# A change to a kernel

A Trainium2 kernel in raw Bass. Each change is traced through the code before it is run; then its result is given, and at the end why.

## The inputs

From the reference program:

~~~python
D_MODEL = 1024
BATCH = 1
SEQ = 256
DEPTH = 1
HEAD_DIM = 64
D_MIX = D_MODEL
GDN_HEADS = (D_MIX // 2) // HEAD_DIM
GDN_WIDTH = GDN_HEADS * HEAD_DIM
SWA_Q_HEADS = (D_MIX - GDN_WIDTH) // HEAD_DIM
SWA_KV_HEADS = 2
SWA_GROUP = SWA_Q_HEADS // SWA_KV_HEADS
SWA_WIDTH = SWA_Q_HEADS * HEAD_DIM
SWA_KV_WIDTH = SWA_KV_HEADS * HEAD_DIM
WINDOW = 128
CONV_WIDTH = 4
CHUNK = 64
D_FF = ((8 * D_MODEL // 3 + 255) // 256) * 256
PROJ_WIDTH = 4 * GDN_WIDTH + 2 * GDN_HEADS + SWA_WIDTH + 2 * SWA_KV_WIDTH
EPS = 1e-6
DEPTH_2 = 2
N_MIXERS = 2
N_HEADS = 16
HEAD_DIM_2 = D_MODEL // N_HEADS
CONV_WIDTH_2 = 3
BRANCHES = ((128, 1), (512, 4), (2048, 16))
NUM_BUCKETS = 32
MAX_DISTANCE = 2048
D_FF_2 = ((8 * D_MODEL // 3 + 255) // 256) * 256
NEG_INF = -1e30
_drawn_inputs = setup_inputs
def setup_inputs(seed=0):
    out = dict(first_inputs(seed))
    for name, value in second_inputs(seed + 1).items():
        if name != "x":
            out[name + "_2"] = value
    return out
def setup_inputs(seed=0):
    import zlib
    import numpy as np
    out = dict(_drawn_inputs(seed))
    spreads = {}
    factors = {'q_norm_w': 3.393, 'k_norm_w': 3.835, 'rel_bias_2': 3.025, 'sinks': 6.881}
    for name, (base, spread) in spreads.items():
        noise = np.random.default_rng([zlib.crc32(name.encode()), seed]).standard_normal(out[name].shape)
        drawn = base * np.exp(spread * noise) if base else spread * noise
        out[name] = __import__('jax').numpy.asarray(drawn.astype(out[name].dtype))
    for name, factor in factors.items():
        out[name] = (out[name] * factor).astype(out[name].dtype)
    return out
~~~

## The kernel

This version passes the check below. Parts that the changes do not touch are left out, as marked.

~~~python
from contextlib import ExitStack
import numpy as np
import concourse.bass as bass
from concourse import mybir
F32, F32R = mybir.dt.float32, mybir.dt.float32r
ALU, ACT, AX = mybir.AluOpType, mybir.ActivationFunctionType, mybir.AxisListType
P = 128
T = 256
TT = T // P
HALF = P // 2
D = 1024
KD = D // P
FF = 2816
JF = FF // 256
HD = 64
EPS = 1e-6
BIG = 1e30
BLOCK = 2048
RING = 3
PER_LEVEL = (0, 1, 0, 1, 1, 2)
OUTPUT_BLOCKS = 4
WARM_NORM1 = 6
H_SHIFT, H_ROOM = (32, 0, 32, 0, 32, 0), 96
NEXP = 6
BY_POOL = range(13, 17)
W_IN, W_OUT = 0, 11
FFN_BASE = [15, 64, 113]
CONV_BASE, CONV_OUT = 48, 60
QKV_BASE, ATT_OUT = 97, 109
N_WEIGHTS = 146
MOD_START = (0, 8, 16, 20, 24)
# ... lines 32 to 38 stand in the diff
STREAM_ORDER += list(zip([r for r in range(N_WEIGHTS + MOD_TOTAL) if r not in {q for q, _, _ in STREAM_ORDER}],
                         ["mod"] * MOD_TOTAL, range(MOD_TOTAL)))
STREAM_ORDER.sort()
GATES_LAST = {6: 8, 7: 9, 8: 10, 9: 6, 10: 7}
ROW_OF = {(kind, n): r for r, kind, n in STREAM_ORDER}
LOADS = [(kind, n, ROW_OF[kind, GATES_LAST.get(n, n) if kind == "w" else n])
         for _, kind, n in STREAM_ORDER if kind == "w" or n >= MOD_START[1]]
LOAD_AT = {(kind, n): i for i, (kind, n, _) in enumerate(LOADS)}
def weight_load(w):
    return LOAD_AT["w", w]
def mod_load(m):
    return LOAD_AT["mod", m]
def gate_block(f, j):
    return FFN_BASE[f] + max(3 * j - 1, 0)
def down_block(f, j):
    return FFN_BASE[f] + 3 * j + (4 if j < JF - 1 else 2)
def steps_of_pe():
    at, n = {}, 0
    for w in range(FFN_BASE[0]):
        n += 1
        at[w] = n
    for f, (mixer, count) in enumerate(((CONV_BASE, 16), (QKV_BASE, 16), (N_WEIGHTS, 0))):
        for j in range(JF):
            for t in range(TT):
                n += 1
                at[f, j, t] = n
            at[gate_block(f, j)] = at[gate_block(f, j) + 1] = n
            if j:
                n += 1
                at[down_block(f, j - 1)] = n
        n += 1
        at[down_block(f, JF - 1)] = n
# ... lines 71 to 78 left out
def slots():
    at = {w: w % 3 for w in range(FFN_BASE[0])}
# ... lines 81 to 90 left out
CONSTS = dict(ident=P, headsel=2, ones=1, flip=P, tri=P, future=P, levels=(NEXP + 1) * P, alibi=384)
# ... lines 92 to 94 left out
    out, at = {}, 0
# ... lines 96 to 105 left out
BIG_INDEX = {n: i for i, (n, _) in enumerate(BIG_LIST)}
def big_reads(upto, engine):
    return sum(e == engine for _, e in BIG_LIST[:upto + 1])
class Semaphores:
    def __init__(self, new):
# ... lines 111 to 129 left out
        self.mod_summed = new("mod_summed")
        self.mod_ready = new("mod_ready")
# ... lines 132 to 136 left out
        self.acc_tile_done = new("acc_tile_done")
# ... lines 138 to 151 left out
        self.x_ready = new("x_ready")
# ... lines 153 to 246 left out
def build(nc, stream, x_in, consts_in, vectors_in, gab_in, t5_onehot, t5_log, rel_bias, out):
    t5_scratch = nc.dram_tensor("t5_scratch", (16, 384), F32, kind="Internal")
    with ExitStack() as ctx:
# ... lines 250 to 266 left out
        mods = sb("mods", [P, 48])
# ... lines 268 to 281 left out
        h_hi, h_lo = normed(0)
# ... lines 283 to 289 left out
        level_mask = [consts[:, C_AT["levels"][0] + P * i:C_AT["levels"][0] + P * (i + 1)] for i in range(NEXP + 1)]
# ... lines 291 to 420 left out
        def _(sp):
            def load(i):
                if i >= RING:
                    kind, n, _ = LOADS[i - RING]
# ... lines 425 to 455 left out
        def _(pool):
            pool.memset(c_columns[:, :, :], 0.0).then_inc(s.pool_zeroed, 1)
            pool.memset(zero_r[:, :].bitcast(F32), 0.0).then_inc(s.pool_zeroed, 1)
            pool.memset(pad[:, :, 0:3], 0.0).then_inc(s.pool_zeroed, 1)
            pool.wait_ge(s.consts_loaded, 16)
            pool.tensor_copy(second_ident[:, :].rearrange("p (o n) -> p o n", o=2),
                             second_by_offset(ident.unsqueeze(1), 1)[:, 0]).then_inc(s.pool_zeroed, 1)
            pool.wait_ge(s.t5_row, 1)
            pool.dma_start(t5_scratch.ap(), t5r[:, :]).then_inc(s.t5_stored, 16)
            four = lambda b: b.rearrange("p (i c) -> p i c", i=4)
            pool.wait_ge(s.masks_loaded, 16)
            pool.wait_ge(s.head_rms, 1)
            for gi in range(4):
                rk = hs[:, 2, 16 * (gi // 2):16 * (gi // 2) + 8].rearrange("p (i two) -> p i two", two=2)[:, :, gi % 2]
                pool.wait_ge(s.d_ready, gi + 1)
                pool.tensor_tensor(four(DT[:, gi, :]), four(DT[:, gi, :]), rk.unsqueeze(2).broadcast_to([P, 4, P]),
                                   ALU.mult).then_inc(s.d_normed, 1)
            pool.wait_ge(s.t5_stored, 16)
            for gi in range(4):
                pool.wait_ge(s.big_read_dve, big_reads(BIG_INDEX[f"kk{gi}"], "dve"))
                pool.tensor_tensor(four(XT[:, gi, :]), four(AT[:, gi, :]), level_mask[0].unsqueeze(1).broadcast_to([P, 4, P]),
                                   ALU.mult).then_inc(s.x_masked, 1)
            pool.wait_ge(s.row_scaled, 1)
            for l in range(1, NEXP):
                for p in range(2):
                    if l > 1:
                        pool.wait_ge(s.p_ready, 2 * (l - 2) + p + 1)
                    below = second_by_offset(blocks_of(AT, p), l)
                    mask = second_by_offset(level_mask[l].unsqueeze(1), l).broadcast_to([P, 8, 1 << l, HALF >> l])
                    pool.tensor_tensor(below_cols[:, p, :].rearrange("p (q o n) -> p q o n", q=8, o=1 << l),
                                       below, mask, ALU.mult).then_inc(s.below_ready, 1)
            pool.wait_ge(s.lo_ready, BY_POOL[0])
            for w in BY_POOL:
# ... lines 489 to 494 stand in the diff
            pool.wait_ge(s.tables_loaded, 32)
        @block.scalar
        def _(act):
            steps = [0]
            def link(ins):
                steps[0] += 1
                ins.then_inc(s.act_step, 1)
                act.wait_ge(s.act_step, steps[0])
            act.dma_start(vec[:, :], vectors_in).then_inc(s.vectors_loaded, 16)
            act.dma_start(consts[:, 0:N_FIRST], consts_in[:, 0:N_FIRST]).then_inc(s.consts_loaded, 16)
            act.dma_start(gab_w[:, :], gab_in).then_inc(s.gab_loaded, 16)
            act.dma_start(oh, t5_onehot).then_inc(s.t5_loaded, 16)
            act.dma_start(rb[:, :], rel_bias).then_inc(s.t5_loaded, 16)
            act.dma_start(t5l, t5_log).then_inc(s.t5_loaded, 16)
            def hi(w):
                r = weight_load(w)
                act.wait_ge(raw_landed[r % RING], (r // RING + 1) * 16)
                if FORMER[w] is not None:
                    act.wait_ge(s.block_used, STEP[FORMER[w]])
                act.activation(high_of(w), raw_of(r), ACT.Copy).then_inc(s.hi_ready, 1)
            def squares(n):
                link(act.activation(root_tmp[:, :], ones, ACT.Sqrt))
                for m in range(KD):
                    if n:
                        act.wait_ge(s.x_ready, 8 * (n - 1) + m + 1)
                    elif m % 4 == 0:
                        act.wait_ge(s.x_upper_loaded if m else s.x_lower_loaded, 16)
                    act.activation(nt[:, m, :], x[:, m, :], ACT.Square).then_inc(s.squared, 1)
            def root(n):
                act.wait_ge(s.inv_ready, n + 1)
                act.activation(rms[:, :], inv[:, :], ACT.Sqrt).then_inc(s.rms_ready, 1)
                if n in (2, 4):
# ... lines 527 to 552 left out
            hi(1)
# ... lines 554 to 567 left out
            for w in range(6):
                hi(w + 2)
# ... lines 570 to 576 left out
                    feature(w - 1)
                if w == 0:
                    act.wait_ge(s.gab_product, 1)
                    act.activation(gabT, B[0][0:16, 0:T], ACT.Copy).then_inc(s.gab_copied, 1)
                if w == 2:
                    act.wait_ge(s.gate_dve, 1)
                    act.activation(gt[:, 1, :], gt[:, 0, :], ACT.Exp).then_inc(s.gate_exp, 1)
                    act.activation(gt[:, 3, :], gt[:, 2, :], ACT.Exp).then_inc(s.gate_exp, 1)
                    act.activation(gt[:, 4, 0:8], vecs("a_log"), ACT.Exp).then_inc(s.gate_exp, 1)
                    act.wait_ge(s.gate_dve, 2)
                    act.activation(gt[:, 5, :], gt[:, 7, :], ACT.Ln).then_inc(s.gate_exp, 1)
            two = lambda b: b.rearrange("p (a b) -> p a b", a=2)
            def window_queries(w):
                act.wait_ge(s.block_used, w + 1)
                act.activation(qs[:, 2 * (w - 6):2 * (w - 6) + 2, :], two(A[w % 4]), ACT.Copy).then_inc(s.proj_evac, 1)
                act.activation(head_sq[w - 2], A[w % 4], ACT.Square).then_inc(s.head_squared, 1)
            def gates(w):
                act.wait_ge(s.block_used, w + 1)
                act.activation(zT[:, 2 * (w - 9):2 * (w - 9) + 2, :], two(A[w % 4]), ACT.Copy).then_inc(s.proj_evac, 1)
            hi(8)
            feature(5)
            window_queries(6)
            act.wait_ge(s.head_inv, 1)
            act.activation(hs[:, 2, :], hs[:, 1, :], ACT.Sqrt).then_inc(s.head_rms, 1)
            hi(9)
            window_queries(7)
            act.wait_ge(s.decay_dve, 1)
            act.activation(kds[:, 1, :], kds[:, 0, :], ACT.Exp).then_inc(s.decay_act, 1)
            hi(10)
            act.wait_ge(s.block_used, 9)
            act.activation(ks[:, :], A[0][:, 0:256], ACT.Copy).then_inc(s.proj_evac, 1)
            act.activation(swa_vT, A[0][:, 256:512], ACT.Copy).then_inc(s.proj_evac, 1)
            act.activation(head_sq[6][:, 0:256], A[0][:, 0:256], ACT.Square).then_inc(s.head_squared, 1)
            act.wait_ge(s.big_ready, BIG_INDEX["eg"] + 1)
            act.activation(eg.rearrange("p a b -> p (a b)"), big("eg")[:, :], ACT.Exp).then_inc(s.big_read_act, 1)
            hi(11)
            for gi in range(4):
                act.wait_ge(s.d_shifted, gi + 1)
                act.activation(DT[:, gi, :], DT[:, gi, :], ACT.Exp).then_inc(s.d_ready, 1)
            gates(9)
            hi(12)
            act.wait_ge(s.head_inv, 2)
            act.activation(ss[:, 2, :], ss[:, 1, :], ACT.Sqrt).then_inc(s.head_rms, 1)
            act.wait_ge(s.v_transposed, 1)
            act.activation(vs[:, :, :].rearrange("p t c -> p (t c)"), A[3][:, 0:T], ACT.Copy).then_inc(s.v_ready, 1)
            gates(10)
            hi(13)
            def exps(a, sc, hhs=range(4)):
                st = soft_of(a)
                act.wait_ge(s.negmax_ready, a + 1)
                for hh in hhs:
                    for part, (c0, c1) in enumerate(((0, 256), (256, 384))):
                        act.activation(sc[:, hh, c0:c1], sc[:, hh, c0:c1], ACT.Exp,
                                       bias=st[:, 1, 2 * hh + part:2 * hh + part + 1],
                                       accum_out=st[:, 2, 2 * hh + part:2 * hh + part + 1]).then_inc(s.exp_ready, 1)
                if a < 2 and hhs[-1] == 3:
                    act.activation(st[:, 3, :], st[:, 3, :], ACT.Exp).then_inc(s.exp_ready, 1)
            def probs_copy(a, bank, pT):
                if a == 0:
                    act.wait_ge(s.row_scaled, 2)
                for hh in range(4):
                    act.wait_ge(s.ptrans_ready, 4 * a + hh + 1)
                    act.activation(pT[:, hh, :], bank[hh][:, 0:384], ACT.Copy).then_inc(s.ptrans_copied, 1)
            def pv_high(a, bank, dst):
                act.wait_ge(s.pv_ready, a + 1)
                act.activation(dst, bank.rearrange("p (a b) -> p a b", a=2), ACT.Copy).then_inc(s.pv_hi, 1)
            def compact_copy(l, p):
                act.wait_ge(s.xc_ready, 2 * (l - 1) + p + 1)
                act.activation(XC[:, p, :], B[2 + p][:, :], ACT.Copy).then_inc(s.xc_copied, 1)
            def below_copy(l, p):
                act.wait_ge(s.p_ready, 2 * (l - 1) + p + 1)
                act.activation(Pm[:, p, :], B[p][:, 0:256], ACT.Copy).then_inc(s.p_copied, 1)
            def corner_copy(p):
                act.wait_ge(s.p_ready, 2 * (NEXP - 1) + p + 1)
                act.activation(Pm6[p], B[p][HALF:P, :], ACT.Copy).then_inc(s.corner_copied, 1)
            def full_copy(n, gi, bank):
                act.wait_ge(s.xf_ready, n)
                act.activation(X[:, gi, :], bank[:, :], ACT.Copy).then_inc(s.xf_copied, 1)
            for gi in range(4):
                act.wait_ge(s.xtr_ready, gi + 1)
                act.activation(X[:, gi, :].rearrange("p (i lo hi) -> p i hi lo", lo=4, hi=32),
                               big(f"tr{gi}")[:, :].rearrange("p (i hi lo) -> p i hi lo", lo=4, hi=32), ACT.Copy).then_inc(s.x_copied, 1)
            for l in range(1, NEXP):
                for p in range(2):
                    compact_copy(l, p)
                    below_copy(l, p)
                if l == 2:
                    exps(0, sc1, range(2))
                if l == 3:
                    exps(0, sc1, range(2, 4))
                if l == 4:
                    exps(1, sc_other, range(2))
                if l == 5:
                    probs_copy(0, A, pT1)
                    exps(1, sc_other, range(2, 4))
                    pv_high(0, A[0], h_hi[:, 4:6, :])
            corner_copy(0)
            full_copy(1, 0, B[2])
            corner_copy(1)
            full_copy(2, 2, B[3])
            full_copy(3, 1, B[0])
            full_copy(4, 3, B[1])
            probs_copy(1, A, pT1)
            pv_high(1, A[0], h_hi[:, 6:8, :])
            act.wait_ge(s.u_ready, 1)
            act.activation(u0, B[0][:, :], ACT.Copy).then_inc(s.u_copied, 1)
            act.wait_ge(s.proj_evac, 6)
            act.activation(zT[:, :, :], zT[:, :, :], ACT.Silu).then_inc(s.gates_ready, 1)
            act.wait_ge(s.o0_ready, 1)
            for par in range(2):
                rows = slice(64 * par, 64 * par + 64)
                act.activation(oT[rows, :, 0:P], B[2 + par][rows, :].rearrange("p (a b) -> p a b", a=4), ACT.Copy).then_inc(s.o_copied, 1)
            act.wait_ge(s.vn_ready, 1)
            act.activation(vn, B[0][:, :], ACT.Copy).then_inc(s.vn_copied, 1)
            act.wait_ge(s.o1_ready, 1)
            for par in range(2):
                rows = slice(64 * par, 64 * par + 64)
                act.activation(oT[rows, :, P:T], B[par][rows, :].rearrange("p (a b) -> p a b", a=4), ACT.Copy).then_inc(s.o_copied, 1)
            act.wait_ge(s.o_copied, 4)
            act.activation(osq, oT, ACT.Square).then_inc(s.o_squared, 1)
            act.wait_ge(s.o_inv, 1)
            act.activation(os_[:, 2, :], os_[:, 1, :], ACT.Sqrt).then_inc(s.o_rms, 1)
            for i in range(2):
                act.wait_ge(s.o_gated, i + 1)
                act.activation(h_hi[:, 2 * i:2 * i + 2, :], oT[:, 2 * i:2 * i + 2, :], ACT.Copy).then_inc(s.o_hi_done, 1)
            hi(14)
            hi(15)
            hi(16)
            def silu(f, j, t):
                act.wait_ge(s.block_used, STEP[f, j, t])
                if f + j:
                    act.wait_ge(s.hid_ready, TT * (JF * f + j - 1) + t + 1)
                act.activation(sg[:, T * t:T * t + T], B[t][:, 0:256], ACT.Silu,
                               scale=rms[:, t:t + 1] if f else 1.0).then_inc(s.silu_ready, 1)
            def hid_high(f, j):
                act.wait_ge(s.ht_ready, JF * f + j + 1)
                act.activation(hid_parts(j)[0].rearrange("p a b -> p (a b)"), B[2][:, :], ACT.Copy).then_inc(s.hid_hi_ready, 1)
# ... lines 714 to 732 left out
            def ffn(f, following):
# ... lines 734 to 739 left out
                for j in range(JF):
                    if j:
                        hi(down_block(f, j - 1))
                    hi(gate_block(f, j + 1) if j < JF - 1 else down_block(f, j))
# ... lines 744 to 751 left out
                    if j < JF - 1:
                        hi(gate_block(f, j + 1) + 1)
                    elif following:
                        hi(following)
# ... lines 756 to 758 left out
                    if j == JF - 1 and following:
                        hi(following + 1)
                    if j:
                        hid_high(f, j)
                if following:
                    hi(following + 2)
            ffn(0, CONV_BASE)
            turn(2)
            for i in range(4):
                w = CONV_BASE + 3 * i
                if i == 0:
                    hi(w + 3)
                hi(w + 4)
                hi(w + 5)
                hi(w + 6)
                act.wait_ge(s.by_ready, i + 1)
                act.activation(o_hi[:, 2 * i:2 * i + 2, :], yb, ACT.Copy).then_inc(s.by_hi, 1)
            hi(FFN_BASE[1])
            hi(FFN_BASE[1] + 1)
# ... lines 778 to 780 left out
            for i in range(5):
                w, a = QKV_BASE + 3 * i, i + 1
                if i == 0:
                    hi(w + 3)
                if i < 4:
                    hi(w + 4)
                if i:
                    exps(a, sc2)
                if i < 4:
                    hi(w + 5)
                    hi(w + 6)
# ... lines 792 to 797 left out
            hi(FFN_BASE[2])
            hi(FFN_BASE[2] + 1)
# ... lines 800 to 812 left out
        def _(dve):
# ... lines 814 to 818 left out
            def lo(w):
                dve.wait_ge(s.hi_ready, w)
                dve.tensor_tensor(low_of(w), raw_of(weight_load(w)), high_of(w), ALU.subtract).then_inc(s.lo_ready, 1)
            def accumulate(m):
                r = mod_load(m)
                part = max(i for i in range(4) if MOD_START[i] <= m)
                k = m - MOD_START[part]
                mod_acc = mod_accs[part]
                dve.wait_ge(raw_landed[r % RING], 16 * (r // RING + 1))
                if k:
                    dve.wait_ge(s.mod_accumulated, m - MOD_START[1])
                if part < 2:
                    if k == 0:
                        dve.tensor_scalar(mod_acc, raw[:, r % RING, :], c_act[:, 0:1], None, ALU.mult).then_inc(s.mod_accumulated, 1)
                    else:
                        dve.scalar_tensor_tensor(out=mod_acc, in0=raw[:, r % RING, :], scalar=c_act[:, k:k + 1],
                                                 in1=mod_acc, op0=ALU.mult, op1=ALU.add).then_inc(s.mod_accumulated, 1)
                    return
                lower, upper = raw[:, r % RING, 0:BLOCK // 2], raw[:, r % RING, BLOCK // 2:]
                if k == 0:
                    link(dve.tensor_scalar(mod_acc, lower, c_act[:, 0:1], None, ALU.mult))
                else:
                    link(dve.scalar_tensor_tensor(out=mod_acc, in0=lower, scalar=c_act[:, 2 * k:2 * k + 1],
                                                  in1=mod_acc, op0=ALU.mult, op1=ALU.add))
                dve.scalar_tensor_tensor(out=mod_acc, in0=upper, scalar=c_act[:, 2 * k + 1:2 * k + 2],
                                         in1=mod_acc, op0=ALU.mult, op1=ALU.add).then_inc(s.mod_accumulated, 1)
            def modulation(part):
                dve.wait_ge(s.mod_summed, part)
# ... lines 847 to 854 left out
                ins.then_inc(s.mod_ready, 1)
# ... lines 856 to 862 left out
            def first_low(k):
                dve.wait_ge(s.h_hi_ready, k + 1)
                dve.tensor_tensor(h_lo[:, k, :], nt[:, k, :], h_hi[:, k, :], ALU.subtract).then_inc(s.h_lo_ready, 1)
            def first_scales(half):
# ... lines 867 to 869 left out
                dve.tensor_tensor(a1[:, c], a1[:, c], vecs("norm1")[:, c], ALU.mult).then_inc(s.mod_ready, 1)
            def first_shifts(half):
                c, at = slice(4 * half, 4 * half + 4), 484 + 8 * half
                dve.wait_ge(s.rows_summed, 2 * half + 2)
                dve.tensor_tensor(mods[:, c], STAT[:, at:at + 4], vecs("b_ada")[:, c], ALU.add).then_inc(s.mod_ready, 1)
                dve.wait_ge(s.mod_ready, 2 * half + 2)
# ... lines 876 to 890 left out
            def residual(last):
                for m in range(KD):
                    if m < KD - 2:
                        dve.wait_ge(s.acc_tile_done, m // 2 + 1)
                    else:
                        dve.wait_ge(s.block_used, last + 1)
                    dve.scalar_tensor_tensor(out=x[:, m, :], in0=acc[:, 256 * m:256 * m + 256], scalar=gate1[:, m:m + 1], in1=x[:, m, :],
                                             op0=ALU.mult, op1=ALU.add).then_inc(s.x_ready, 1)
# ... lines 899 to 924 left out
            lo(1)
# ... lines 926 to 934 left out
            for w in range(6):
# ... lines 936 to 940 left out
                lo(w + 2)
# ... lines 942 to 996 left out
            lo(8)
# ... lines 998 to 1000 left out
            lo(9)
# ... lines 1002 to 1011 left out
            lo(10)
# ... lines 1013 to 1063 left out
                for hh in hhs:
                    dve.wait_ge(s.scores_ready, 4 * a + hh + 1)
                    if a < 2:
                        head = 2 * a + hh // 2 + 4 * (hh % 2)
                        ins = dve.scalar_tensor_tensor(out=sc[:, hh, :], in0=const("alibi"), scalar=2.0 ** -(head + 1),
                                                       in1=bank[hh][:, 0:384], op0=ALU.mult, op1=ALU.add)
                    else:
                        ins = dve.tensor_tensor(sc[:, hh, :], t5[:, 4 * (a - 2) + hh, :], bank[hh][:, 0:384], ALU.add)
                    ins.then_inc(s.scores_biased, 1)
                    dve.wait_ge(s.scores_biased, 4 * a + hh + 1)
                    for part, (c0, c1) in enumerate(((0, 256), (256, 384))):
                        link(dve.tensor_reduce(st[:, 0, 2 * hh + part:2 * hh + part + 1], sc[:, hh, c0:c1], AX.X, ALU.max))
                if hhs[-1] < 3:
                    return
                if a < 2:
                    sk = sink2[:, 4 * a:4 * a + 4, :].rearrange("p h t -> p (h t)")
                    link(dve.tensor_tensor(st[:, 0, :], st[:, 0, :], sk, ALU.max))
                    link(dve.tensor_tensor(st[:, 3, :], sk, st[:, 0, :], ALU.subtract))
                dve.tensor_scalar(st[:, 1, :], st[:, 0, :], -1.0, None, ALU.mult).then_inc(s.negmax_ready, 1)
            def softmax_div(a, sc):
                st = soft_of(a)
                dve.wait_ge(s.exp_ready, 8 * (a + 1) + min(a + 1, 2))
                if a < 2:
                    link(dve.tensor_tensor(st[:, 4, :], st[:, 2, :], st[:, 3, :], ALU.add))
                    link(dve.reciprocal(st[:, 5, :], st[:, 4, :]))
                else:
                    link(dve.reciprocal(st[:, 5, :], st[:, 2, :]))
                for hh in range(4):
                    for part, (c0, c1) in enumerate(((0, 256), (256, 384))):
                        dve.tensor_scalar(sc[:, hh, c0:c1], sc[:, hh, c0:c1], st[:, 5, 2 * hh + part:2 * hh + part + 1],
                                          None, ALU.mult).then_inc(s.probs_ready, 1)
            def pv_low(a, bank, dst, high):
                dve.wait_ge(s.pv_hi, a + 1)
                dve.tensor_tensor(dst, bank.rearrange("p (a b) -> p a b", a=2), high, ALU.subtract).then_inc(s.pv_lo, 1)
            at = MOD_START[1]
            next_w = W_OUT
            softmax_max(0, A, sc1, range(2))
            for l in range(1, NEXP):
                now, then = X_of[l], X_of[l + 1]
                for p in range(2):
                    if now is not then:
                        dve.wait_ge(s.x_updated, 4 * (l - 2) + 2 * p + 2)
                        dve.tensor_copy(turned_to_next(blocks_of(then, p))[:, :, :, :, 1], turned_from(blocks_of(now, p), l)[:, :, :, :, 1])
                for p in range(2):
                    dve.wait_ge(s.qt_ready, 2 * (l - 1) + p + 1)
                    for par, q in enumerate((B[p][:, 256:512], B[2 + p][:, 0:256])):
                        old, new = blocks_of_parity(now, p, par), blocks_of_parity(then, p, par)
                        if now is then:
                            dve.tensor_tensor(new[:, :, 0:HALF], old[:, :, 0:HALF], q.rearrange("p (q c) -> p q c", q=4),
                                              ALU.subtract).then_inc(s.x_updated, 1)
                        else:
                            dve.tensor_tensor(turned_to_next(new)[:, :, :, :, 0], turned_from(old, l)[:, :, :, :, 0],
                                              q.rearrange("p (q e high) -> p q e high", q=4, high=2), ALU.subtract).then_inc(s.x_updated, 1)
                if l == 1:
                    softmax_max(0, A, sc1, range(2, 4))
                if l == 2:
                    softmax_max(1, A, sc_other, range(2))
                if l == 3:
                    softmax_max(1, A, sc_other, range(2, 4))
                if l == 4:
                    softmax_div(0, sc1)
                if l == 5:
                    pv_low(0, A[0], h_lo[:, 4:6, :], h_hi[:, 4:6, :])
                    softmax_div(1, sc_other)
                for _ in range(PER_LEVEL[l - 1]):
                    if next_w < BY_POOL[0]:
                        lo(next_w)
                        next_w += 1
                    else:
                        accumulate(at)
                        at += 1
            for p in range(2):
                dve.wait_ge(s.qt_ready, 2 * (NEXP - 1) + p + 1)
                corner = X[0:HALF, 2 * p:2 * p + 2, :].rearrange("p g (i c) -> p (g i) c", c=P)[:, :, HALF:P]
                dve.tensor_tensor(corner, corner, B[2 + p][0:HALF, :].rearrange("p (q c) -> p q c", c=HALF),
                                  ALU.subtract).then_inc(s.xt_ready, 1)
            pv_low(1, A[0], h_lo[:, 6:8, :], h_hi[:, 6:8, :])
            for _ in range(PER_LEVEL[NEXP - 1]):
                if next_w < BY_POOL[0]:
                    lo(next_w)
                    next_w += 1
                else:
                    accumulate(at)
                    at += 1
            dve.wait_ge(s.s_ready, 1)
            dve.tensor_copy(S1, B[1][:, 0:256]).then_inc(s.s_copied, 1)
            dve.wait_ge(s.r_ready, 1)
            v4 = lambda ap, par: ap.rearrange("p (i two e) -> p i two e", two=2, e=HD)[:, :, par, :]
            for par in range(2):
                dve.tensor_tensor(v4(r1, par), v4(vb[:, 1, :], par), B[par][:, 0:256].rearrange("p (i e) -> p i e", e=HD),
                                  ALU.subtract).then_inc(s.r_done, 1)
            for _ in range(OUTPUT_BLOCKS):
                accumulate(at)
                at += 1
            dve.wait_ge(s.o_sums, 1)
            link(dve.tensor_scalar(os_[:, 0, :], B[2][:, 0:16], 1.0 / HD, EPS, ALU.mult, ALU.add))
            dve.reciprocal(os_[:, 1, :], os_[:, 0, :]).then_inc(s.o_inv, 1)
            for i in range(2):
                dve.wait_ge(s.o_rows, i + 1)
                o = oT[:, 2 * i:2 * i + 2, :]
                link(dve.scalar_tensor_tensor(out=o, in0=o, scalar=vecs("gdn_w"), in1=two(B[i]), op0=ALU.mult, op1=ALU.mult))
                dve.wait_ge(s.gates_ready, 1)
                dve.tensor_tensor(o, o, zT[:, 2 * i:2 * i + 2, :], ALU.mult).then_inc(s.o_gated, 1)
            for i in range(2):
                dve.wait_ge(s.o_hi_done, i + 1)
                dve.tensor_tensor(h_lo[:, 2 * i:2 * i + 2, :], oT[:, 2 * i:2 * i + 2, :], h_hi[:, 2 * i:2 * i + 2, :],
                                  ALU.subtract).then_inc(s.o_lo_done, 1)
            while at < MOD_START[3]:
# ... lines 1172 to 1179 stand in the diff
                if i < 3:
                    dve.wait_ge(s.acc_tile_done, 3 * r + i + 1)
                else:
                    dve.wait_ge(s.block_used, STEP[last])
                piece = xt[:, t, 512 * c:512 * c + 512]
                bank = acc_of[r][2 * c + t]
                if r == 1:
                    dve.wait_ge(s.bc_copied, c + 1)
                    if i:
                        dve.wait_ge(s.xt_done, i)
                    link(dve.tensor_tensor(hid, bank, along[:, 512 * c:512 * c + 512], ALU.mult))
                    dve.tensor_tensor(piece, hid, piece, ALU.add).then_inc(s.xt_done, 1)
                else:
                    dve.tensor_tensor(piece, bank, piece, ALU.add).then_inc(s.xt_done, 1)
            def turn(n, last):
                def low(k):
                    dve.wait_ge(s.h_hi_ready, 8 * n + 2 * (k // 2) + 2)
                    high, low = normed(n)
                    dve.scalar_tensor_tensor(out=low[:, k, :], in0=turned(n, k), scalar=norm_scale[n][:, k:k + 1],
                                             in1=high[:, k, :], op0=ALU.mult, op1=ALU.subtract).then_inc(s.h_lo_ready, 1)
                for i in range(3):
                    add_piece(n - 1, i, *BY_FEATURES[i], last)
                for k in range(4):
                    low(k)
                add_piece(n - 1, 3, *BY_FEATURES[3], last)
                for k in range(4, KD):
                    low(k)
                dve.wait_ge(s.piece_squared, 4 * (n - 1))
                link(dve.tensor_tensor(ms[:, :], piece_sums[:, :, 0], piece_sums[:, :, 1], ALU.add))
                link(dve.tensor_scalar(ms[:, :], ms[:, :], 1.0 / D, EPS, ALU.mult, ALU.add))
                dve.reciprocal(inv[:, :], ms[:, :]).then_inc(s.inv_ready, 1)
            def product(f, j, t):
# ... lines 1212 to 1225 left out
            def ffn(f, following):
# ... lines 1227 to 1231 left out
                for j in range(JF):
                    if j:
                        lo(down_block(f, j - 1))
                    if f == 0 and j in (2, 3, 4, 5):
                        accumulate(MOD_START[3] + j - 2)
                    lo(gate_block(f, j + 1) if j < JF - 1 else down_block(f, j))
# ... lines 1238 to 1240 left out
                    if j < JF - 1:
                        lo(gate_block(f, j + 1) + 1)
                    elif following:
                        lo(following)
# ... lines 1245 to 1249 left out
                if following:
                    lo(following + 1)
# ... lines 1252 to 1254 left out
            for i in range(4):
                w = CONV_BASE + 3 * i
                if i == 0:
                    lo(w + 2)
                    lo(w + 3)
                    dve.wait_ge(s.row_copied, 1)
                    link(dve.tensor_tensor(rrow2[:, :], rrow[:, :], rrow[:, :], ALU.mult))
                lo(w + 4)
                dve.wait_ge(s.block_used, STEP[w + 1])
                link(dve.tensor_tensor(two(c_sb), two(conv_banks[i % 2][1]), both(rrow2[:, :]), ALU.mult))
                lo(w + 5)
# ... lines 1266 to 1281 left out
                lo(w + 6)
                dve.wait_ge(s.by_hi, i + 1)
                dve.tensor_tensor(o_lo[:, 2 * i:2 * i + 2, :], yb, o_hi[:, 2 * i:2 * i + 2, :], ALU.subtract).then_inc(s.by_lo, 1)
            lo(FFN_BASE[1])
            lo(FFN_BASE[1] + 1)
# ... lines 1287 to 1291 left out
            for i in range(5):
# ... lines 1293 to 1295 left out
                if i < 4:
                    if i == 0:
                        lo(w + 2)
                        lo(w + 3)
                        dve.wait_ge(s.row_copied, 2)
                        link(dve.tensor_scalar(back(rrow2[:, :], TT), rrow[:, :].rearrange("p (n c) -> p n c", n=TT), HD ** -0.5, None, ALU.mult))
                    lo(w + 4)
# ... lines 1303 to 1306 left out
                    lo(w + 5)
                if i:
                    softmax_div(a, sc2)
                if i < 4:
                    dve.wait_ge(s.block_used, STEP[w + 1])
                    dve.tensor_tensor(k2[:, i % 2, :, :], two(A[1]), both(rrow[:, :]), ALU.mult).then_inc(s.qk_scaled, 1)
                    lo(w + 6)
                if i:
                    pv_low(a, A[3] if i < 4 else Bs[0], o_lo[:, 2 * i - 2:2 * i, :], o_hi[:, 2 * i - 2:2 * i, :])
            lo(FFN_BASE[2])
            lo(FFN_BASE[2] + 1)
# ... lines 1318 to 1341 left out
        def _(pe):
# ... lines 1343 to 1348 left out
            def column_half(w, bank, ks, after_one=None):
# ... lines 1350 to 1353 left out
                for k in ks:
# ... lines 1355 to 1361 left out
                    for mt in range(2):
                        c = slice(P * mt, P * mt + P)
                        ins = three(bank[:, 256 * mt:256 * mt + 256], wh[:, k, c], wl[:, k, c], h_hi[:, k, :], h_lo[:, k, :],
# ... lines 1365 to 1367 left out
            def column_block(w, bank, n=None, halfway=None, after_two=None):
# ... lines 1369 to 1373 left out
                for k, mt in order:
# ... lines 1375 to 1381 left out
                    ins = three(bank[:, 256 * mt:256 * mt + 256], wh[:, k, c], wl[:, k, c], h_hi[:, k, :], h_lo[:, k, :],
                                k == 0 and mt == 0, k == KD - 1)
                ins.then_inc(s.block_used, 1)
            def row_block(w, oh_, ol_, k0, first=False, n=None, tiles=range(KD)):
                pe.wait_ge(s.lo_ready, w + 1)
                wh, wl = high_of(w), low_of(w)
                for m in tiles:
                    c = slice(P * (m % 2), P * (m % 2) + P)
                    for k in range(2):
                        ins = three(acc[:, 256 * m:256 * m + 256], wh[:, 4 * k + m // 2, c], wl[:, 4 * k + m // 2, c],
                                    oh_[:, k0 + k, :], ol_[:, k0 + k, :], first and k == 0 and m % 2 == 0, False)
                    if n is not None and m % 2 and m < KD - 1:
                        ins.then_inc(s.acc_tile_done, 1)
                        if m >= 5:
                            square_sums(n, m - 5)
                            square_sums(n, m - 4)
                if tiles[-1] == KD - 1:
                    ins.then_inc(s.block_used, 1)
# ... lines 1400 to 1447 left out
            def row_sums(half, u):
                pe.wait_ge(s.rows_copied, 2 * half + u + 1)
                if half + u:
                    pe.wait_ge(s.mod_ready, 2 * half + u)
# ... lines 1452 to 1455 left out
            def warm(n):
                for _ in range(n):
# ... lines 1458 to 1479 left out
            def modulation(part, columns=range(16)):
# ... lines 1481 to 1483 left out
                if columns[-1] == (15, 15, 7, 7)[part]:
                    ins.then_inc(s.mod_summed, 1)
# ... lines 1486 to 1503 left out
            for w in range(6):
                project(w)
                if w == 0:
                    pe.wait_ge(s.gab_lo, 1)
                    for k in range(KD):
                        a, b = gab_wh[:, 16 * k:16 * k + 16], gab_wl[:, 16 * k:16 * k + 16]
                        ins = three(B[0][0:16, 0:T], a, b, h_hi[:, k, :], h_lo[:, k, :], k == 0, k == KD - 1)
# ... lines 1511 to 1685 left out
            def last_below(p):
                pe.wait_ge(s.x_updated, 4 * (NEXP - 2) + 2 * p + 2)
                for q in range(8):
                    gi, i = 2 * p + q // 4, q % 4
                    ins = mm(B[p][HALF:P, HALF * q:HALF * q + HALF], AT[0:HALF, gi, P * i + HALF:P * i + P],
                             X_of[NEXP][0:HALF, gi, P * i:P * i + HALF], True, True)
                ins.then_inc(s.p_ready, 1)
            def turn_full(gi, bank):
                for i in range(4):
                    ins = pe.transpose(bank[:, P * i:P * i + P], X_of[NEXP][:, gi, P * i:P * i + P], ident)
# ... lines 1696 to 1705 left out
            for l in range(1, NEXP):
# ... lines 1707 to 1743 left out
            row_block(W_OUT, h_hi, h_lo, 4, first=True, tiles=range(0, 3))
# ... lines 1745 to 1761 left out
            row_block(W_OUT, h_hi, h_lo, 4, first=True, tiles=range(3, 6))
# ... lines 1763 to 1765 left out
                ins = mm(B[0][:, e], inv_of(h, 1), r1[:, e], True, True)
            ins.then_inc(s.vn_ready, 1)
            row_block(W_OUT, h_hi, h_lo, 4, first=True, tiles=range(6, 8))
            pe.wait_ge(s.vn_copied, 1)
            for h in range(8):
                r = slice(64 * (h % 2), 64 * (h % 2) + 64)
                i = h // 2
                mm(B[h % 2][r, P * i:P * i + P], vn[:, HD * h:HD * h + HD], qk_of(h, 1), h < 2, False)
            for h in range(8):
                r = slice(64 * (h % 2), 64 * (h % 2) + 64)
                i = h // 2
                ins = mm(B[h % 2][r, P * i:P * i + P], S1[r, HD * i:HD * i + HD], qdT[r, i, :], False, True)
            ins.then_inc(s.o1_ready, 1)
            row_block(W_OUT + 1, h_hi, h_lo, 6, tiles=range(0, 4))
            pe.wait_ge(s.o_squared, 1)
            for t in range(TT):
                for i in range(4):
                    ins = mm(B[2][:, 8 * t + 2 * i:8 * t + 2 * i + 2], osq[:, i, P * t:P * t + P], headsel, True, True)
            ins.then_inc(s.o_sums, 1)
            row_block(W_OUT + 1, h_hi, h_lo, 6, tiles=range(4, 6))
            pe.wait_ge(s.o_rms, 1)
            for j in range(2):
                for i in range(2):
                    for par in range(2):
                        for t in range(TT):
                            h = 2 * (2 * j + i) + par
                            ins = mm(B[j][64 * par:64 * par + 64, T * i + P * t:T * i + P * t + P],
                                     os_[:, 2, 8 * t + h:8 * t + h + 1].broadcast_to([P, HD]), ident, True, True)
                ins.then_inc(s.o_rows, 1)
            row_block(W_OUT + 1, h_hi, h_lo, 6, tiles=range(6, 8))
            pe.wait_ge(s.o_lo_done, 1)
            row_block(W_OUT + 2, h_hi, h_lo, 0)
# ... lines 1798 to 1805 stand in the diff
                high, low = normed(n)
                if t == 0:
                    pe.wait_ge(s.lo_ready, w + 2)
                if f + j:
                    pe.wait_ge(s.hid_ready, TT * (JF * f + j - 1) + t + 1)
                tok, bank = slice(P * t, P * t + P), two(B[t])
                for k in range(KD):
                    if j + t == 0:
                        if k == 2 and after_two is not None:
                            after_two()
                        pe.wait_ge(s.h_lo_ready, 8 * n + k + 1)
                    mm(bank, high[:, k, tok], wh[:, k, :, :], k == 0, False)
                    mm(bank, high[:, k, tok], wl[:, k, :, :], False, False)
                    ins = mm(bank, low[:, k, tok], wh[:, k, :, :], False, k == KD - 1)
                ins.then_inc(s.block_used, 1)
            def turn_hid(f, j):
                pe.wait_ge(s.hid_ready, TT * (JF * f + j) + TT)
                if f + j:
                    pe.wait_ge(s.hid_lo_ready, JF * f + j)
                for i in range(2):
                    for t in range(TT):
                        ins = pe.transpose(B[2][:, T * i + P * t:T * i + P * t + P], hid[:, T * t + P * i:T * t + P * i + P], ident)
                ins.then_inc(s.ht_ready, 1)
            def x_by_tokens():
                for c, t in BY_FEATURES:
                    for i in range(4):
                        ins = pe.transpose(A[2 * c + t][:, P * i:P * i + P], x[:, 4 * c + i, P * t:P * t + P], ident)
                    ins.then_inc(s.xt_psum, 1)
            def spread(f, half):
                if f == 0:
                    pe.wait_ge(s.mod_ready, 7)
                if half:
# ... lines 1838 to 1843 left out
            def ffn(f):
                if f == 0:
                    sums(1, 2)
                    rstd(1)
                    for _ in range(WARM_NORM1):
# ... lines 1849 to 1887 left out
            for i in range(5):
# ... lines 1889 to 1892 left out
                if i < 4:
# ... lines 1894 to 1900 left out
                    for t in range(TT):
                        tok = slice(P * t, P * t + P)
                        for k in range(KD):
                            ins = three(A[2][:, 256 * t:256 * t + 256], h_hi[:, k, tok], h_lo[:, k, tok], wh[:, k, :], wl[:, k, :],
# ... lines 1905 to 1922 left out
def shape_constants():
# ... lines 1924 to 1929 left out
    for l in range(NEXP + 1):
# ... lines 1931 to 1951 left out
def lay_out(v):
# ... lines 1953 to 1983 left out
    for _, kind, n in STREAM_ORDER:
# ... lines 1985 to 1988 left out
        k, at = n - MOD_START[part], MOD_COLS[part]
# ... lines 1990 to 2030 left out
~~~

## The check

Each version is built for the chip and then run in the instruction-level simulator with its race detector on. The run must end, and the outputs must be finite and agree with the reference within bounds. A version can fail by a data race, a semaphore race, a deadlock, NaN or inf, wrong values, a read of memory that it has not written, or a refusal by the build. The simulator fills memory that was never written with NaN and refuses most reads of bytes that still belong to an earlier tile.

## Change 1, to the kernel above

~~~diff
--- before.py
+++ after.py
@@ -32,7 +32,7 @@
 MOD_COLS = (0, 2048, 4096, 5120)
 MOD_TOTAL = MOD_START[-1]
 LOOP_W = 14
-MOD_AT = ((0, 8), (LOOP_W, 12)) + tuple((FFN_BASE[0] + 3 * j + 2, 1) for j in (2, 3, 4, 5))
+MOD_AT = ((0, 8), (LOOP_W, 8), (LOOP_W + 1, 4)) + tuple((FFN_BASE[0] + 3 * j + 2, 1) for j in (2, 3, 4, 5))
 def raw_index(w):
     return w + sum(n for at, n in MOD_AT if at <= w)
 STREAM_ORDER = [(raw_index(w), "w", w) for w in range(N_WEIGHTS)]
@@ -489,6 +489,7 @@
                 pool.wait_ge(s.hi_ready, w)
                 pool.tensor_tensor(low_of(w), raw_of(weight_load(w)), high_of(w), ALU.subtract).then_inc(s.lo_ready, 1)
             pool.wait_ge(s.x_ready, 8)
+            pool.wait_ge(s.mod_summed, 2)
             pool.dma_start(t5[:, :, 0:256], bass.AP(t5_scratch, 0, [[1, P], [384, 16], [1, 256]])).then_inc(s.tables_loaded, 16)
             pool.dma_start(t5[:, :, 256:384], bass.AP(t5_scratch, 128, [[1, P], [384, 16], [1, 128]])).then_inc(s.tables_loaded, 16)
             pool.memset(cu[:, :, 0:2], 0.0).then_inc(s.pool_zeroed, 1)
@@ -1172,8 +1173,8 @@
                 accumulate(at)
                 at += 1
             modulation(1)
+            residual(14)
             modulation(2)
-            residual(14)
             dve.wait_ge(s.lo_ready, BY_POOL[-1] + 1)
             both = lambda row: row.unsqueeze(1).broadcast_to([P, 2, T])
             def add_piece(r, i, c, t, last):
@@ -1798,8 +1799,8 @@
             pe.wait_ge(s.o_copied, 2)
             modulation(1)
             pe.wait_ge(s.o_lo_done, 2)
+            row_block(W_OUT + 3, h_hi, h_lo, 2, n=1)
             modulation(2, range(8))
-            row_block(W_OUT + 3, h_hi, h_lo, 2, n=1)
             def gate_up(f, j, t, after_two=None):
                 w, n = gate_block(f, j), 2 * f + 1
                 wh, wl = pair_of((w_hi, w_hi2), w), pair_of((w_lo, w_lo2), w)
~~~

### Trace

1. The hunks, in order.
 - `MOD_AT`: the 12 modulation blocks in front of weight 14 become 8 in front of 14 and 4 in front of 15. This touches stream rows, `LOADS`, the `raw` ring and `raw_landed`.
 - Pool: `pool.wait_ge(s.mod_summed, 2)` is added ahead of the two `t5` table DMAs.
 - DVE: `residual(14)` moves ahead of `modulation(2)`; touched are `x`, `gate1`, `mods` and `STAT`.
 - PE: `row_block(W_OUT + 3, ..., n=1)` moves ahead of `modulation(2, range(8))`; touched are `acc`, the square sums and the modulation columns.

2. Stream rows. `raw_index(14)` was 14+8+12=34 and is now 14+8+8=30; `raw_index(15)` is 35 both times. The free rows up to w15 are 0..7 (mods 0..7), 22..29 (mods 8..15) and 31..34 (mods 16..19). `LOADS` skips mods below 8, so w0..w13 are loads 0..13, mods 8..15 are 14..21, w14 is 22, mods 16..19 are 23..26 and w15 is 27. Both host and kernel use `STREAM_ORDER`, so the names agree.

3. Can the ring of 3 lock? Mod 18 is load 25 and reuses the place of load 22, w14. That needs `hi(14)` on ACT and then Pool's `lo`. ACT reaches `hi(14)` after `o_gated` 2, which DVE raises before `while at < MOD_START[3]`. w14 itself is load 22 and follows mod 13 (load 19), which is among the four `OUTPUT_BLOCKS` accumulations 11..14. w15 follows mod 17. If each place is released by its last reader (the release line is left out), no cycle forms.

4. Does the new order lock PE against DVE? `row_block(14)` at m=5 calls `square_sums(1, 0)` and `(1, 1)`. These need squares of x tiles 0 and 1, hence `x_ready` from `residual`, which needs `acc_tile_done` 1, raised at m=1, and gate1 from `modulation(1)`, already summed by PE. Tiles 6 and 7 wait `block_used` 15, which `row_block(14)` raises. DVE then waits `mod_summed` 2, which PE raises next. The chain runs.

5. Pool's wait. Formerly `x_ready` 8 implied that DVE had passed `modulation(2)`, hence `mod_summed` 2. The added wait restores that ordering for the `t5` write. `mod_summed` rises only on PE, in part order 1, 2, 3, so the value 2 names part 2.

6. Which PSUM bank does PE's modulation use? `acc` is 8 x 256 fp32 = 2048 columns, four banks, leaving the four B banks. In the FFN, `gate_up` uses B[0] and B[1], and `turn_hid` uses B[2]. `first_shifts` reads row sums at `STAT[:, 484:488]` and `STAT[:, 492:496]`, so STAT is a bank holding several small statistics. The wait `o_copied` 2 in front of `modulation(1)` covers the copies out of B[2] and B[3]. The binding line itself is left out.

7. Is an accumulation group cut? The new PE order is: `square_sums(1, 0)`, `square_sums(1, 1)` inside `row_block`; `modulation(2, range(8))`; then `sums(1, 2)` in `ffn(0)`, which by its arguments carries on from tile 2. The old order had no modulation between tiles 1 and 2. The one-shot column sums elsewhere, as in `o_sums`, are written `True, True`; modulation's matmul is left out but is of that kind. The Trainium skill's PSUM page states that a `first_mm` matmul clears the written bits of the whole 2 KiB bank in the quadrants it writes, and that a later matmul without it then overwrites. If the squares accumulate in STAT, tile 2 replaces the sum of tiles 0 and 1.

8. Size of that effect: six of eight tiles remain, so the mean square falls by about a quarter and `rstd(1)` grows by about 15 percent. The first FFN's input is then wrong but finite.

9. Could DVE's `modulation(2)` read of STAT also meet `sums(1, 2)` writes? Formerly the squares waited on `x_ready`, which followed that read. Now all `x_ready` increments precede it, so nothing printed orders the two. The columns are likely disjoint; only a bank-level conflict would result. In the old code DVE's `modulation(1)` read and PE's `modulation(2)` write show no printed ordering either, so this is the weaker suspicion.

10. Weighing: the ring, Pool's wait and the PE/DVE chain close. The square-sum group split by column sums in a shared statistics bank is the main fault; it depends on the unprinted bank of `square_sums`, but would occur on every schedule. The forecast is wrong values, with a bank conflict second.

Verdict before the run: it gives wrong values (chance of passing: 36 in 100).

### Result

The version failed with a data race.

~~~text
RaceCondition: Single-core race (core 0)
READ(mods) without proper synchronization with prior op WRITE(mods) which is DVE instruction #259, but this READ is only synchronized with DVE instructions through #257.
Prior Instruction I-2239 : DVE TensorTensor wait:S[mod_summed]>=1 out=[dt.float32@mods_set+16:[[48, 128], [1, 16]]] in=[dt.float32@bank7_set+480:[[512, 128], [1, 16]], dt.float32@vec_set+80:[[211, 128], [1, 16]]] op=AluOpType.add  update:S[mod_ready]++1
Current Instruction I-2241 : DVE TensorScalarPtr wait:S[acc_tile_done]>=1 out=[dt.float32@x_res_set:[[2048, 128], [1, 256]]] in=[dt.float32@acc_set:[[2048, 128], [1, 256]], dt.float32@mods_set+16:[[48, 128], [1, 1]], dt.float32@x_res_set:[[2048, 128], [1, 256]]] op0=AluOpType.mult reverse0=False op1=AluOpType.add reverse1=False apply_transpose=False is_tensor_scalar_addr=False is_scalar_tensor_tensor=True is_tensor_tensor_scan=False negate_second_output=False  update:S[x_ready]++1
~~~

## Trying a fix

The message: DVE #259 (I-2239), `modulation(1)`, writes `mods` 16 to 31; I-2241, tile 0 of `residual(14)`, reads column 16 as `gate1`, synchronised only through #257. Hoisting `residual(14)` removed the intervening `modulation(2)`. The two `first_scales` and two `first_shifts` raise `mod_ready` to 4, #259 to 5; `residual` must wait for 5.
`x_ready` no longer covers `modulation(2)`, so DVE is given a wait for `mod_ready` 6 before later readers as well. PE gets the same wait before `sums(1, 2)`.
Step 7's group cut is likely too. Splitting `row_block` before tile 5 puts PE's `modulation(2)` ahead of every square sum, while tiles 0 to 4 and `residual` stay hoisted.

~~~diff
--- before.py
+++ after.py
@@ -1174,6 +1174,8 @@
                 at += 1
             modulation(1)
+            dve.wait_ge(s.mod_ready, 5)
             residual(14)
             modulation(2)
+            dve.wait_ge(s.mod_ready, 6)
             dve.wait_ge(s.lo_ready, BY_POOL[-1] + 1)
             both = lambda row: row.unsqueeze(1).broadcast_to([P, 2, T])
@@ -1800,6 +1802,8 @@
             modulation(1)
             pe.wait_ge(s.o_lo_done, 2)
-            row_block(W_OUT + 3, h_hi, h_lo, 2, n=1)
+            row_block(W_OUT + 3, h_hi, h_lo, 2, n=1, tiles=range(0, 5))
             modulation(2, range(8))
+            row_block(W_OUT + 3, h_hi, h_lo, 2, n=1, tiles=range(5, 8))
+            pe.wait_ge(s.mod_ready, 6)
             def gate_up(f, j, t, after_two=None):
                 w, n = gate_block(f, j), 2 * f + 1
~~~

Count 5 orders the write of `gate1` before its read, and count 6 orders `modulation(2)` before later work. `spread` waiting for 7 supports both counts. Tiles 0 to 4 need nothing from `modulation(2)`, and its accumulations precede `residual`, so no cycle appears. The square-sum group stays whole. The remaining risk is an unprinted reader that relied on the old meaning of `x_ready`, or an unprinted release in the ring. Chance of passing: 77 in 100.

The patched version passed the check.

The run confirms that the patched version, not run on a chip, passes. `mod_ready` 5 on DVE cures the reported race. The two waits for 6 and the `row_block` split rest on left-out lines; no run tested them alone. They may be more order than needed: tiles 5 to 7 return behind PE's `modulation(2)`, and `sums(1, 2)` loses its overlap with DVE's. `residual` is hoisted only in part: its tiles 4 to 7 wait for `acc_tile_done` 3 or `block_used` 15, which PE now raises after its `modulation(2)`, so only tiles 0 to 3 can run ahead of that call. The wait for 5 could also open `residual`.

## Why change 1 failed

The deciding rule is on the Trainium skill's VectorE page: issue order on DVE does not make a written value visible to the next instruction, a per-partition scalar operand included. Before the change, a wait inside the intervening `modulation(2)` likely covered the add; most of its body is not printed.

A chip is exposed as well. The same page measured such operands read stale without a semaphore, in consecutive instructions. DVE accumulates through mod 19 before `modulation(1)`, so `acc_tile_done` may already be met and give no delay. Not run on a chip.

The trace in hindsight. Step 4 went wrong. It wrote that x needs "gate1 from `modulation(1)`, already summed by PE" and tested only for a cycle. It assumed that DVE's add, which follows `mod_summed`, had landed when `residual` read it. The printed `residual` has no wait on `mod_ready`, and the diff puts it straight after `modulation(1)`.

Step 7 named another fault, a square-sum group cut by `modulation(2, range(8))`, and step 8 put a size on it. The failing run stopped at the race and shows no values, and the patched version puts that call ahead of the squares of `row_block`, so neither run settles this forecast. The step made it depend on the bank of the squares, which is not printed. Step 10 nevertheless ranked it as the main fault, with a bank conflict second, and left out the unordered read of `gate1`, which is what the run reported.

Step 9's DVE order, `residual(14)` ahead of `modulation(2)`, remains in the patched version, but PE now waits for `mod_ready` 6 before `sums(1, 2)`. Steps 2, 3 and 5 recount correctly.

To carry over. When an instruction on the VectorE queue is moved closer to an earlier one whose result it reads, check each such operand, per-partition scalars included, for a wait or an explicit drain that orders the read after the write: a wait on the semaphore that the writer raises, or on an increment that is itself ordered after that write, or a drain between the two. A wait on another engine's semaphore does not cover it unless that engine's increment is itself ordered after that write.
